# A change to a kernel

A Trainium2 kernel in Tile for eight cores. Each change is traced through the code before it is run; then its result is given, and at the end why.

## The inputs

From the reference program:

~~~python
D_MODEL = 1024
BATCH = 1
SEQ = 512
DEPTH = 2
HEAD_DIM = 64
D_MIX = D_MODEL
DIFF_WIDTH = D_MIX // 2
DIFF_HEADS = DIFF_WIDTH // (2 * HEAD_DIM)
SWA_WIDTH = D_MIX - DIFF_WIDTH
SWA_HEADS = SWA_WIDTH // HEAD_DIM
SWA_KV_HEADS = 2
SWA_GROUP = SWA_HEADS // SWA_KV_HEADS
WINDOW = 128
BLOCK = 128
ROPE_THETA = 10000.0
D_FF = -(-8 * D_MODEL // (3 * 256)) * 256
EPS = 1e-6
NEG = -1e30
DQ_DIFF = DIFF_HEADS * 2 * HEAD_DIM
DK_DIFF = DIFF_HEADS * 2 * HEAD_DIM
DV_DIFF = DIFF_HEADS * 2 * HEAD_DIM
DQ_SWA = SWA_HEADS * HEAD_DIM
DK_SWA = SWA_KV_HEADS * HEAD_DIM
DV_SWA = SWA_KV_HEADS * HEAD_DIM
SPLITS = tuple(np.cumsum([DQ_DIFF, DK_DIFF, DV_DIFF, DQ_SWA, DK_SWA])[:].tolist())
D_IN_PROJ = DQ_DIFF + DK_DIFF + DV_DIFF + DQ_SWA + DK_SWA + DV_SWA
kernel_name = "hymba_diffattn_swa_sink_sandwich_adaln"
_drawn_inputs = setup_float32
def setup_float32(seed: int = 0) -> dict:
    key = jax.random.key(0)
    ks = jax.random.split(key, 20)
    f32 = jnp.float32
    nrm = lambda k, shape, s: jax.random.normal(k, shape, f32) * s
    gain = lambda k, shape: 1.0 + 0.02 * jax.random.normal(k, shape, f32)
    return {
        "x": nrm(ks[0], (BATCH, SEQ, D_MODEL), 1.0),
        "c": nrm(ks[1], (BATCH, D_MODEL), 1.0),
        "ada_w": nrm(ks[2], (DEPTH, D_MODEL, 6 * D_MODEL), 0.5 * D_MODEL ** -0.5),
        "ada_b": nrm(ks[3], (DEPTH, 6 * D_MODEL), 0.02),
        "g_mix_pre": gain(ks[4], (DEPTH, D_MODEL)),
        "g_mix_post": gain(ks[5], (DEPTH, D_MODEL)),
        "g_ffn_pre": gain(ks[6], (DEPTH, D_MODEL)),
        "g_ffn_post": gain(ks[7], (DEPTH, D_MODEL)),
        "w_in": nrm(ks[8], (DEPTH, D_MODEL, D_IN_PROJ), D_MODEL ** -0.5),
        "lambda_q1": nrm(ks[9], (DEPTH, HEAD_DIM), 0.1),
        "lambda_k1": nrm(ks[10], (DEPTH, HEAD_DIM), 0.1),
        "lambda_q2": nrm(ks[11], (DEPTH, HEAD_DIM), 0.1),
        "lambda_k2": nrm(ks[12], (DEPTH, HEAD_DIM), 0.1),
        "subln_g": gain(ks[13], (DEPTH, 2 * HEAD_DIM)),
        "sinks": nrm(ks[14], (DEPTH, SWA_HEADS), 0.5),
        "w_out": nrm(ks[15], (DEPTH, D_MIX, D_MODEL), D_MIX ** -0.5),
        "w_gate": nrm(ks[16], (DEPTH, D_MODEL, D_FF), D_MODEL ** -0.5),
        "w_up": nrm(ks[17], (DEPTH, D_MODEL, D_FF), D_MODEL ** -0.5),
        "w_down": nrm(ks[18], (DEPTH, D_FF, D_MODEL), D_FF ** -0.5),
    }
def setup_float32(seed=0):
    import zlib
    import numpy as np
    out = dict(_drawn_inputs(seed))
    spreads = {}
    factors = {'g_mix_pre': 6.206,
     'g_mix_post': 5.997,
     'g_ffn_pre': 5.162,
     'g_ffn_post': 6.918,
     'lambda_q1': 8.0,
     'lambda_k1': 3.756,
     'lambda_q2': 3.335,
     'lambda_k2': 2.902,
     'subln_g': 6.787,
     'sinks': 8.0}
    for name, (base, spread) in spreads.items():
        noise = np.random.default_rng([zlib.crc32(name.encode()), seed]).standard_normal(out[name].shape)
        drawn = base * np.exp(spread * noise) if base else spread * noise
        out[name] = __import__('jax').numpy.asarray(drawn.astype(out[name].dtype))
    for name, factor in factors.items():
        out[name] = (out[name] * factor).astype(out[name].dtype)
    return out
def setup_inputs():
    return {k: jnp.asarray(v).astype(jnp.bfloat16) for k, v in setup_float32(0).items()}
~~~

## The kernel

This version passes the check below. Parts that the changes do not touch are left out, as marked.

~~~python
import math
import ml_dtypes
import numpy as np
import concourse.bass as bass
import concourse.tile as tile
from concourse import mybir
BF = mybir.dt.bfloat16
F32 = mybir.dt.float32
F16 = mybir.dt.float16
AF = mybir.ActivationFunctionType
ALU = mybir.AluOpType
AX = mybir.AxisListType
ET = mybir.EngineType
ALL = ("core_a", "core_b", "hbm")
GROUPS = [list(range(8))]
L = 2
D = 1024
NEG = 1e30
# ... lines 19 to 27 left out
def _tables():
    bf = ml_dtypes.bfloat16
# ... lines 30 to 34 left out
    rope = np.zeros((8, 128, 4, 64), np.float32)
    for r in range(8):
        rows = 128 * np.arange(4)[:, None] + 16 * r + np.arange(16)[None, :]
        qrows = rows.reshape(4, 2, 8).transpose(1, 0, 2).reshape(-1)
        rows = rows.reshape(-1)
        rope[r, :, 0] = -0.125 * cos[qrows][:, d].T
        rope[r, :, 1] = -0.125 * sin[qrows][:, d].T
# ... lines 42 to 71 stand in the diff
        tc.sbuf_pool(name="act", bufs=1) as ap,
        tc.psum_pool(name="ps", bufs=8) as psp,
        tc.manual_schedule(engines={ET.SP, ET.Activation, ET.PE, ET.DVE, ET.Pool}),
    ):
        def psum(shape=(128, 512), dt=F32):
            return psp.tile(list(shape), dt, name="ps", tag="ps")
        def act(*a, **k):
            return nc.scalar.activation(*a, **k)
        cT = pp.tile([128, 1], BF, name="cT")
# ... lines 81 to 104 stand in the diff
        scr32 = pp.tile([1, 1], F32, name="scr32")
        def gate(src, dt=F16):
            nc.sync.dma_start(out=(scr16 if dt == F16 else scr32)[:], in_=src)
# ... lines 108 to 115 stand in the diff
        def load_wout(l):
# ... lines 117 to 127 stand in the diff
            nc.sync.dma_start(out=t[0:96, 2, :], in_=ins["w_down"][l, 256:352, :])
            wd[l] = t
# ... lines 130 to 137 stand in the diff
        nc.vector.memset(ones_e[:], 1.0 / 128)
        epst = pp.tile([128, 1], F32, name="epst")
        nc.vector.memset(epst[:], 1e-6)
# ... lines 141 to 144 left out
        def warm(n):
            ps = psum()
            for _ in range(n):
                nc.tensor.matmul(ps[:], lhsT=ones_d[:], rhs=junk[:], start=True, stop=True, skip_group_check=True)
# ... lines 149 to 168 left out
        class Mods:
            def __init__(self, l, t0, t1):
                self.l, self.t0, self.t1, self.n = l, t0, t1, t1 - t0
            def part(self):
                l, t0, t1, n = self.l, self.t0, self.t1, self.n
                ps = psum((128, n, 2))
                for t in range(t0, t1):
                    nc.tensor.matmul(
                        ps[:, t - t0, :], lhsT=ada[l][:, 128 * t : 128 * t + 128], rhs=cact[:],
                        start=True, stop=True, skip_group_check=True,
                    )
                self.p = pp.tile([128, n], F32, name=f"mpart{l}_{t0}")
                nc.vector.tensor_reduce(self.p[:], ps[:], axis=AX.X, op=ALU.add)
            def gather(self):
                self.all = pp.tile([128, 8, self.n], F32, name=f"mall{self.l}_{self.t0}")
                with tc.collective(replica_groups=GROUPS, shared_outs=[self.all[:]], sems=1) as cc:
                    inc = cc.remote_dma_broadcast_einops(
                        self.all[:], self.p[:], remote_sem=cc.sems[0], repeat="R p f -> S p R f"
                    )
                    cc.wait_inc(cc.sems[0], inc, acquire=[self.all[:]])
            def total(self):
                l, t0, t1 = self.l, self.t0, self.t1
                m = pp.tile([128, self.n], F32, name=f"mod{l}_{t0}")
# ... lines 192 to 198 stand in the diff
                nc.tensor.matmul(ss[:], lhsT=ones[:], rhs=sq[:, k * n : (k + 1) * n], start=(k == 0), stop=(k == nchunk - 1))
            ln = ap.tile([128, n], F32, name="ln", tag=f"ln{n}", bufs=2)
            act(ln[:], ss[:], AF.Ln, bias=epst[:])
            rs = ap.tile([128, n], F32, name="rs", tag=f"rs{n}", bufs=2)
            act(rs[:], ln[:], AF.Exp, scale=-0.5)
            return rs
        def bc(t, n=32):
            return t.unsqueeze(2).to_broadcast([128, 8, n])
        def bcr(t, n=32):
            return t[:, None, :].to_broadcast([128, 8, n])
        def scale_vec(name, sc, g, plus1):
            t = pp.tile([128, 8], F32, name=name)
            nc.vector.scalar_tensor_tensor(
                t[:], in0=sc, scalar=(1.0 if plus1 else 0.0), in1=g, op0=ALU.add, op1=ALU.mult
            )
            return t
        def big(shape, dt=F32):
            return ap.tile(shape, dt, name="big", tag="big", bufs=6)
# ... lines 217 to 219 left out
        for i, nm in enumerate(["lambda_q1", "lambda_k1", "lambda_q2", "lambda_k2"]):
# ... lines 221 to 224 left out
        for i in range(2):
            nc.gpsimd.dma_start(
                out=sinkv[64 * i : 64 * i + 64, :],
                in_=ins["sinks"][:, i : i + 1].rearrange("l o -> o l").to_broadcast([64, 2]),
            )
        for u in range(2):
# ... lines 231 to 236 stand in the diff
            nc.tensor.transpose(psx[:, k, :], xrow[:, 128 * k : 128 * k + 128], ident[0:64, 0:64])
# ... lines 238 to 244 stand in the diff
        vT = pp.tile([128, 162], F32, name="vT")
        nc.vector.tensor_copy(vT[:], psb[:, 0:162])
        bT = vT[:, 0:96]
        gT = [[vT[:, 96 + 16 * i + 8 * l : 96 + 16 * i + 8 * l + 8] for l in range(L)] for i in range(4)]
# ... lines 249 to 251 left out
        nc.vector.tensor_tensor(
            xr[:].rearrange("p k (f r) -> p f k r", f=2), xT[:],
            rs0[:].rearrange("p (f r) -> p f r", f=2).unsqueeze(2).to_broadcast([128, 2, 8, 32]), op=ALU.mult,
        )
        rot32 = pp.tile([128, 128], F32, name="rot32")
        nc.vector.tensor_copy(rot32[:], rot)
# ... lines 258 to 264 stand in the diff
            b4 = lambda t: t[:, ks].unsqueeze(2).to_broadcast([128, 4, 64])
            nc.vector.tensor_tensor(xr[:, ks], xr[:, ks], b4(A1), op=ALU.mult)
            nc.vector.tensor_tensor(xr[:, ks], xr[:, ks], b4(sh1), op=ALU.add)
            nc.scalar.copy(h[:, ks], xr[:, ks])
# ... lines 269 to 275 stand in the diff
        nc.vector.tensor_reduce(lsum[:], lprod[:].rearrange("p a l e -> p (a l) e"), axis=AX.X, op=ALU.add)
        lexp = pp.tile([128, 4], F32, name="lexp")
        act(lexp[:], lsum[:], AF.Exp)
        nc.vector.tensor_tensor(lv[64:128, :], lexp[64:128, 2:4], lexp[64:128, 0:2], op=ALU.subtract)
        gsubs = pp.tile([128, 2], F32, name="gsubs")
        nsink = pp.tile([128, 2], F32, name="nsink")
        nc.vector.tensor_scalar(nsink[:], sinkv[:], -1.0, None, op0=ALU.mult)
        for l in range(L):
# ... lines 284 to 296 stand in the diff
                    nc.tensor.matmul(Aq[:, t, :], lhsT=w_in[l][k][:, c0 : c0 + 128],
                                     rhs=hx[:, k, :].rearrange("p (j b t) -> p b j t", j=4, b=2),
                                     start=first and i == 0, stop=last and i == len(hs) - 1, skip_group_check=True)
            def k_mm(k, t, first, last):
                for i, hx in enumerate(hs):
                    st, sp = first and i == 0, last and i == len(hs) - 1
                    if t < 4:
                        c0 = 512 + 128 * t
# ... lines 305 to 325 stand in the diff
                return rp
            def rope_c(rp, n, i):
                b = big([128, 8, 64], MT)
                nc.vector.tensor_tensor(b[:, 0:n], rp[:], rb(rope[:, i + 1, :], n), op=ALU.mult)
                return b
            qst = ap.tile([128, 8, 2, 32], DT, name="qst", tag="qst")
            kst = ap.tile([128, 8, 2, 64], DT, name="kst", tag="kst")
# ... lines 333 to 393 stand in the diff
                        incs[i] = cc.remote_dma_broadcast_einops(qa[:], qst[:], remote_sem=cc.sems[0], rearrange="R p S u f -> S p R u f")
# ... lines 395 to 408 stand in the diff
                    (nc.vector.tensor_copy if i == 0 else nc.scalar.copy)(
# ... lines 410 to 422 stand in the diff
                    self.i0 = 0 if unit == 0 else max(0, j - 1)
                    self.nb = j + 1 - self.i0
                    self.nk = 128 * self.nb
# ... lines 426 to 431 left out
                def maxes(self):
                    nk = self.nk
                    self.nm = ap.tile([128, 1], F32, name="nm", bufs=8)
# ... lines 435 to 454 left out
                def transp(self):
                    self.nq = nq = 64 if self.unit == 0 else 128
                    self.PT = psum((128, self.nb, nq))
                    for b in range(self.nb):
                        nc.tensor.matmul(self.PT[:, b, :], lhsT=self.P[:, 128 * b : 128 * b + 128], rhs=self.dg[:, 0:nq], start=True, stop=True, skip_group_check=True)
                def evac(self):
                    pt = ap.tile([128, 256], F16, name="pt", bufs=3)
# ... lines 462 to 487 stand in the diff
                        oa[:].rearrange("p r u j t -> p r (u j t)"), ost[:].rearrange("p r u j t -> p r (u j t)"),
                        remote_sem=cc.sems[0], rearrange="R p S f -> S p R f")
                    cc.wait_inc(cc.sems[0], inc, acquire=[oa[:]])
                oas[f] = oa
            def out_proj(f):
                y = psum((128, 8, 32))
                for dt in range(8):
                    for kc in range(8):
                        u, t = kc // 4, kc % 4
                        nc.tensor.matmul(y[:, dt, :], lhsT=w_out[l][:, kc, 128 * dt : 128 * dt + 128],
                                         rhs=oas[f][:, 2 * t : 2 * t + 2, u].rearrange("p b j t -> p j b t"),
# ... lines 499 to 504 stand in the diff
            for i in range(n + 2):
                if i < n:
                    units[i].maxes()
# ... lines 508 to 512 left out
                if 1 <= i <= n:
                    units[i - 1].transp()
# ... lines 515 to 550 stand in the diff
            def gather_h(f, h2):
                ha = pp.tile([128, 8, 8, 32], F16, name=f"ha{f}", tag=f"ha{f}")
                with tc.collective(replica_groups=GROUPS, shared_outs=[ha[:]], sems=1) as cc:
                    inc = cc.remote_dma_broadcast_einops(ha[:], h2[:], remote_sem=cc.sems[0], repeat="R p c f -> S p R c f")
# ... lines 555 to 565 stand in the diff
                n = fw[ft]
                ps = psum((128, 2, 256))
                for k in range(8):
                    for i, w in enumerate((wg[l], wu[l])):
                        nc.tensor.matmul(ps[0:n, i, :].rearrange("p (r t) -> p r t", r=8), lhsT=w[:, k, 128 * ft : 128 * ft + n],
                                         rhs=has[f][:, :, k, :], start=(k == 0 and i == 0), stop=(k == 7), skip_group_check=True)
                gus[f][ft] = ps
            def glu(f, ft):
                n, ps = fw[ft], gus[f][ft]
                th = big([128, 256])
                act(th[0:n], ps[0:n, 0, :], AF.Tanh, scale=0.5)
                a1 = big([128, 256])
                nc.vector.scalar_tensor_tensor(a1[0:n], in0=th[0:n], scalar=1.0, in1=ps[0:n, 0, :], op0=ALU.add, op1=ALU.mult)
# ... lines 579 to 653 stand in the diff
~~~

## The check

Each version is built for the chip and then run in the instruction-level simulator with its race detector on. The run must end, and the outputs must be finite and agree with the reference within bounds. A version can fail by a data race, a semaphore race, a deadlock, NaN or inf, wrong values, a read of memory that it has not written, or a refusal by the build. The simulator fills memory that was never written with NaN and refuses most reads of bytes that still belong to an earlier tile. Tile gives a tile its slot at its first write; tiles of one tag take their slots in the order in which the code first writes them, while other ready work may be reordered; a deadlock over slots is found when the kernel is built.

## Change 1, to the kernel above

~~~diff
--- before.py
+++ after.py
@@ -42,30 +42,32 @@
         rope[r, :, 2] = cos[rows][:, d].T
         rope[r, :, 3] = sin[rows][:, d].T
     rope = rope.reshape(8 * 128, 256)
-    con = np.zeros((8, 128, 1152), np.float32)
-    con[:, :, 0:128] = np.eye(128)
-    con[:, :, 128:192] = np.eye(128)[:, 0:64] + np.eye(128)[:, 64:128]
+    con = np.zeros((128, 384), np.float32)
+    con[:, 0:128] = np.eye(128)
+    con[:, 128:192] = np.eye(128)[:, 0:64] + np.eye(128)[:, 64:128]
     for m in range(128):
         h, dd = (m // 64) * 64, m % 64
         if dd < 32:
-            con[:, h + dd + 32, 256 + m] = -1.0
+            con[h + dd + 32, 256 + m] = -1.0
         else:
-            con[:, h + dd - 32, 256 + m] = 1.0
+            con[h + dd - 32, 256 + m] = 1.0
+    msk = np.zeros((8, 128, 768), np.float32)
     p = np.arange(128) % 64
     k = np.arange(128)[None, :]
     for r in range(8):
         q = (16 * (p // 8) + 8 * (r % 2) + p % 8)[:, None]
-        con[r, :, 384:512] = np.where(k <= q, NEG, 0.0)
+        msk[r, :, 0:128] = np.where(k <= q, NEG, 0.0)
         tri = np.where(k > q, NEG, 0.0)
-        con[r, :, 512:640] = tri
-        con[r, :, 1024:1152] = tri
-    return rope, con.reshape(8 * 128, 1152).astype(bf)
+        msk[r, :, 128:256] = tri
+        msk[r, :, 640:768] = tri
+    return rope, con.astype(bf), msk.reshape(8 * 128, 768).astype(bf)
 def kernel(tc: tile.TileContext, ins: dict, outs: list) -> None:
     nc = tc.nc
     out = outs[0]
-    rope_np, con_np = _tables()
+    rope_np, con_np, msk_np = _tables()
     rope_d = nc.inline_tensor(rope_np, name="rope_tab")
     con_d = nc.inline_tensor(con_np, name="con_tab")
+    msk_d = nc.inline_tensor(msk_np, name="msk_tab")
     with (
         tc.sbuf_pool(name="wts", bufs=1) as wp,
         tc.sbuf_pool(name="per", bufs=1) as pp,
@@ -81,24 +83,25 @@
         nc.sync.dma_start(out=cT[:], in_=ins["c"][0, :].rearrange("(p o) -> p o", o=1))
         ada = [wp.tile([128, 6144], BF, name=f"ada{l}") for l in range(L)]
         nc.sync.dma_start(out=ada[0][:, 0:2048], in_=ins["ada_w"][0, :, 0:2048])
+        con = pp.tile([128, 384], BF, name="con")
+        nc.sync.dma_start(out=con[:], in_=con_d[:, :])
         rowsA = pp.tile([96, 128], BF, name="rowsA")
-        nc.scalar.dma_start(out=rowsA[:], in_=ins["ada_b"][:, :].rearrange("l (t p) -> (l t) p", p=128))
+        nc.sync.dma_start(out=rowsA[:], in_=ins["ada_b"][:, :].rearrange("l (t p) -> (l t) p", p=128))
         rowsB = pp.tile([66, 128], BF, name="rowsB")
         for i, nm in enumerate(["g_mix_pre", "g_mix_post", "g_ffn_pre", "g_ffn_post"]):
-            nc.scalar.dma_start(
+            nc.sync.dma_start(
                 out=rowsB[16 * i : 16 * i + 16, :], in_=ins[nm][:, :].rearrange("l (t p) -> (l t) p", p=128)
             )
-        nc.scalar.dma_start(out=rowsB[64:66, :], in_=ins["subln_g"][:, :])
+        nc.sync.dma_start(out=rowsB[64:66, :], in_=ins["subln_g"][:, :])
+        pid_p = nc.gpsimd.partition_id()
+        xrow = ap.tile([64, 1024], BF, name="xrow", tag="big", bufs=6)
+        for j in range(4):
+            nc.gpsimd.dma_start(
+                out=xrow[16 * j : 16 * j + 16, :], in_=ins["x"][0, bass.ds(pid_p * 16 + 128 * j, 16), :]
+            )
         pid = nc.sync.partition_id()
-        xrow = pp.tile([64, 1024], BF, name="xrow")
-        for j in range(4):
-            nc.sync.dma_start(
-                out=xrow[16 * j : 16 * j + 16, :], in_=ins["x"][0, bass.ds(pid * 16 + 128 * j, 16), :]
-            )
-        con = pp.tile([128, 1152], BF, name="con")
-        nc.sync.dma_start(out=con[:], in_=con_d[bass.ds(pid * 128, 128), :])
         rope = pp.tile([128, 4, 64], F32, name="rope")
-        nc.sync.dma_start(out=rope[:].rearrange("p a b -> p (a b)"), in_=rope_d[bass.ds(pid * 128, 128), :])
+        msk = pp.tile([128, 768], BF, name="msk")
         lamv = pp.tile([128, 4, 2, 64], BF, name="lamv")
         sinkv = pp.tile([128, 2], BF, name="sinkv")
         scr16 = pp.tile([1, 1], F16, name="scr16")
@@ -108,8 +111,8 @@
         w_in = [[None] * 8 for _ in range(L)]
         w_out = [None] * L
         wg, wu, wd = [None] * L, [None] * L, [None] * L
-        def load_win(l):
-            for k in range(8):
+        def load_win(l, ks=range(8)):
+            for k in ks:
                 t = wp.tile([128, 2304], BF, name=f"win{k}", tag=f"win{k}")
                 nc.sync.dma_start(out=t[:], in_=ins["w_in"][l, 128 * k : 128 * k + 128, :])
                 w_in[l][k] = t
@@ -117,11 +120,10 @@
             t = wp.tile([128, 8, 1024], BF, name=f"wout{l}", tag="wout")
             nc.sync.dma_start(out=t[:], in_=ins["w_out"][l].rearrange("(k p) d -> p k d", p=128))
             w_out[l] = t
-        def load_gu(l):
-            for nm, lst in (("w_gate", wg), ("w_up", wu)):
-                t = wp.tile([128, 8, 352], BF, name=f"{nm}{l}", tag=nm)
-                nc.sync.dma_start(out=t[:], in_=ins[nm][l].rearrange("(k p) f -> p k f", p=128))
-                lst[l] = t
+        def load_one(l, nm, lst):
+            t = wp.tile([128, 8, 352], BF, name=f"{nm}{l}", tag=nm)
+            nc.sync.dma_start(out=t[:], in_=ins[nm][l].rearrange("(k p) f -> p k f", p=128))
+            lst[l] = t
         def load_wd(l):
             t = wp.tile([128, 3, 1024], BF, name=f"wd{l}", tag="wd")
             nc.sync.dma_start(out=t[:, 0:2, :], in_=ins["w_down"][l, 0:256, :].rearrange("(k p) d -> p k d", p=128))
@@ -130,8 +132,8 @@
         ident = con[:, 0:128]
         sel64 = con[:, 128:192]
         rot = con[:, 256:384]
-        m_swa = con[:, 384:640]
-        m_dif = con[:, 640:1152]
+        m_swa = msk[:, 0:256]
+        m_dif = msk[:, 256:768]
         ones_d = pp.tile([128, 128], BF, name="ones_d")
         nc.vector.memset(ones_d[:], 1.0 / 1024)
         ones_e = pp.tile([128, 128], BF, name="ones_e")
@@ -192,7 +194,9 @@
                 nc.vector.tensor_reduce(m[:], self.all[:].rearrange("p r n -> p n r"), axis=AX.X, op=ALU.add)
                 nc.vector.tensor_tensor(m[:], m[:], bT[:, 48 * l + t0 : 48 * l + t1], op=ALU.add)
                 return m
-        def rstd_of(sq, ones, n):
+        def rstd_of(sq, ones, n, wm=0):
+            if wm:
+                warm(wm)
             ss = psum((128, n))
             nchunk = sq.shape[-1] // n
             for k in range(nchunk):
@@ -231,6 +235,8 @@
             nc.gpsimd.memset(qbs[1][u][:], 0.0)
         gate(m0.p[0:1, 0:1], F32)
         load_win(0)
+        nc.sync.dma_start(out=rope[:].rearrange("p a b -> p (a b)"), in_=rope_d[bass.ds(pid * 128, 128), :])
+        nc.sync.dma_start(out=msk[:], in_=msk_d[bass.ds(pid * 128, 128), :])
         nc.sync.dma_start(out=ada[0][:, 2048:6144], in_=ins["ada_w"][0, :, 2048:6144])
         psx = psum((128, 8, 64), BF)
         for k in range(8):
@@ -238,7 +244,7 @@
         psb = psum((128, 512), BF)
         nc.tensor.transpose(psb[:, 0:96], rowsA[:], ident[0:96, 0:96])
         nc.tensor.transpose(psb[:, 96:162], rowsB[:], ident[0:66, 0:66])
-        sq = ap.tile([128, 512], BF, name="sq0")
+        sq = big([128, 512], BF)
         act(sq[:], psx[:].rearrange("p k r -> p (k r)"), AF.Square)
         xT = pp.tile([128, 2, 8, 32], F32, name="xT")
         nc.vector.tensor_copy(xT[:].rearrange("p f k r -> p k f r"), psx[:].rearrange("p k (f r) -> p k f r", f=2))
@@ -258,7 +264,8 @@
         mod = m0.total()
         sh1 = mod[:, 0:8]
         A1 = scale_vec("A1_0", mod[:, 8:16], gT[0][0], True)
-        h = ap.tile([128, 8, 64], F16, name="h", bufs=2)
+        h = ap.tile([128, 9, 64], F16, name="h", bufs=2)
+        nc.gpsimd.memset(h[:, 8], 0.0)
         hlo = ap.tile([128, 8, 64], F16, name="hlo")
         for i in range(2):
             ks = slice(4 * i, 4 * i + 4)
@@ -269,7 +276,7 @@
             nc.vector.tensor_tensor(hlo[:, ks], xr[:, ks], h[:, ks], op=ALU.subtract)
         id16 = pp.tile([128, 128], BF, name="id16")
         nc.vector.tensor_scalar(id16[:], ident, 16.0, None, op0=ALU.mult)
-        lprod = pp.tile([128, 2, 2, 64], F32, name="lprod")
+        lprod = big([128, 2, 2, 64])
         nc.vector.tensor_tensor(lprod[:, 0], lamv[:, 0], lamv[:, 1], op=ALU.mult)
         nc.vector.tensor_tensor(lprod[:, 1], lamv[:, 2], lamv[:, 3], op=ALU.mult)
         lsum = pp.tile([128, 4], F32, name="lsum")
@@ -284,13 +291,13 @@
             li = 0.8 - 0.6 * math.exp(-0.3 * l)
             nc.vector.tensor_scalar(lv[64:128, l : l + 1], lv[64:128, l : l + 1], -li, None, op0=ALU.add)
             nc.vector.tensor_scalar(gsubs[:, l : l + 1], gsub[l], 1.0 - li, None, op0=ALU.mult)
-        m0r, m1 = Mods(0, 16, 48), Mods(1, 0, 48)
+        m0r, m1a, m1b = Mods(0, 16, 48), Mods(1, 0, 16), Mods(1, 16, 48)
         fw = [128, 128, 96]
         for l in range(L):
             hs = [h, hlo] if l == 0 else [h]
             DT = F32 if l == 0 else F16
             rotm = rot32[:] if l == 0 else rot
-            Aq, Bk, V0, V1 = psum((128, 8, 64)), psum((128, 6, 64)), psum((64, 512)), psum((64, 128))
+            Aq, Bk, V0, V1 = psum((128, 8, 64)), psum((128, 6, 64)), psum(), psum((128, 128))
             def q_mm(k, t, first, last):
                 c0 = 128 * t if t < 4 else 1536 + 128 * (t - 4)
                 for i, hx in enumerate(hs):
@@ -305,21 +312,28 @@
                         nc.tensor.matmul(Bk[:, t, :], lhsT=w_in[l][k][:, c0 : c0 + 128], rhs=hx[:, k, :],
                                          start=st, stop=sp, skip_group_check=True)
                     else:
-                        v = t - 4
-                        for p0 in (0, 64):
-                            nc.tensor.matmul(Bk[p0 : p0 + 64, t, :], lhsT=w_in[l][k][:, 2048 + 64 * v : 2112 + 64 * v],
-                                             rhs=hx[:, k, :], start=False, stop=sp, skip_group_check=True)
+                        nc.tensor.matmul(Bk[:, t, :], lhsT=wks[:, k, t - 4, :, :].rearrange("p a e -> p (a e)"), rhs=hx[:, k, :],
+                                         start=st, stop=sp, skip_group_check=True)
+            hflat = h[:].rearrange("p k r -> p (k r)")
             def v_mm(k):
-                nc.tensor.matmul(V0[:], lhsT=h[:, k, :], rhs=w_in[l][k][:, 1024:1536], start=(k == 0), stop=(k == 7))
-                nc.tensor.matmul(V1[:], lhsT=h[:, k, :], rhs=w_in[l][k][:, 2176:2304], start=(k == 0), stop=(k == 7))
+                lh = hflat[:, 64 * k : 64 * k + 128]
+                nc.tensor.matmul(V0[:], lhsT=lh, rhs=w_in[l][k][:, 1024:1536], start=(k == 0), stop=(k == 7))
+                nc.tensor.matmul(V1[:], lhsT=lh, rhs=w_in[l][k][:, 2176:2304], start=(k == 0), stop=(k == 7))
+            wks = ap.tile([128, 8, 2, 2, 64], BF, name="wks")
+            for k in range(8):
+                nc.gpsimd.tensor_copy(
+                    wks[:, k], w_in[l][k][:, 2048:2176].rearrange("p (v e) -> p v e", v=2).unsqueeze(2).to_broadcast([128, 2, 2, 64])
+                )
             rb = lambda t, n: t[:, None, :].to_broadcast([128, n, 64])
             MT = F32 if l == 0 else F16
-            def rope_a(src, n, i):
-                raw = ap.tile([128, 8, 64], DT, name="raw", tag="raw", bufs=2)
+            def rope_raw(src, n):
+                raw = big([128, 8, 64], DT)
                 nc.scalar.copy(raw[:, 0:n], src[:])
+                return raw
+            def rope_a(src, n, i, eng=nc.vector):
                 a = big([128, 8, 64], MT)
-                nc.vector.tensor_tensor(a[:, 0:n], src[:], rb(rope[:, i, :], n), op=ALU.mult)
-                return raw, a
+                eng.tensor_tensor(a[:, 0:n], src[:, 0:n], rb(rope[:, i, :], n), op=ALU.mult)
+                return a
             def rope_b(raw, n, i):
                 rp = psum((128, n, 64))
                 nc.tensor.matmul(rp[:], lhsT=rotm, rhs=raw[:, 0:n], start=True, stop=True)
@@ -333,61 +347,71 @@
             vst = ap.tile([64, 8, 192], F16, name="vst")
             qa = pp.tile([128, 8, 2, 32], DT, name=f"qa{l}")
             ka = pp.tile([128, 8, 2, 64], DT, name=f"ka{l}")
-            va = pp.tile([128, 4, 192], F16, name=f"va{l}")
+            va = pp.tile([128, 4, 256], F16, name="va", tag="va")
             def q_add(a, b):
                 for u in range(2):
                     v = lambda t: t[:, 4 * u : 4 * u + 4, :].rearrange("p h (b r) -> p (h b) r", b=2)
                     nc.vector.tensor_tensor(qst[:, :, u, :], v(a), v(b), op=ALU.add)
             def k_add(a, b):
-                for u, n0, n in ((0, 0, 4), (1, 4, 2)):
-                    g = 8 // n
-                    v = lambda t: t[:, n0 : n0 + n, :].unsqueeze(2).to_broadcast([128, n, g, 64])
-                    nc.vector.tensor_tensor(kst[:, :, u, :].rearrange("p (a g) r -> p a g r", g=g), v(a), v(b), op=ALU.add)
+                kd = lambda t: t[:, 0:4, :].unsqueeze(2)
+                ko = kst[:, :, 0, :].rearrange("p (a g) r -> p a g r", g=2)
+                nc.vector.tensor_tensor(ko[:, :, 0:1], kd(a), kd(b), op=ALU.add)
+                nc.scalar.copy(ko[:, :, 1:2], ko[:, :, 0:1])
+                v = lambda t: t[:, 4:6, :].unsqueeze(2).to_broadcast([128, 2, 4, 64])
+                nc.vector.tensor_tensor(kst[:, :, 1, :].rearrange("p (a g) r -> p a g r", g=4), v(a), v(b), op=ALU.add)
             def v_out():
                 nc.scalar.copy(
                     vst[:, :, 0:128].rearrange("p (h m) e -> p h m e", m=2),
-                    V0[:].rearrange("p (h e) -> p h e", h=4).unsqueeze(2).to_broadcast([64, 4, 2, 128]),
+                    V0[0:64, :].rearrange("p (h e) -> p h e", h=4).unsqueeze(2).to_broadcast([64, 4, 2, 128]),
                 )
                 nc.scalar.copy(
                     vst[:, :, 128:192].rearrange("p (v g) e -> p v g e", v=2),
-                    V1[:].rearrange("p (v e) -> p v e", v=2).unsqueeze(2).to_broadcast([64, 2, 4, 64]),
+                    V1[0:64, :].rearrange("p (v e) -> p v e", v=2).unsqueeze(2).to_broadcast([64, 2, 4, 64]),
                 )
             if l == 0:
                 for k in range(8):
+                    for t in range(6):
+                        k_mm(k, t, k == 0 and t == 0, k == 7)
+                    if k == 7:
+                        v_mm(k)
                     for t in range(8):
                         q_mm(k, t, k == 0 and t == 0, k == 7)
-                    for t in range(6):
+                    if k < 7:
+                        v_mm(k)
+                rk = rope_raw(Bk, 6)
+                ka_ = rope_a(Bk, 6, 2)
+                pk = rope_b(rk, 6, 2)
+                rq = rope_raw(Aq, 8)
+                kb_ = rope_c(pk, 6, 2)
+                pq = rope_b(rq, 8, 0)
+                qa_ = rope_a(rq, 8, 0, nc.gpsimd)
+                k_add(ka_, kb_)
+                q_add(qa_, rope_c(pq, 8, 0))
+                v_out()
+                m0r.part()
+            else:
+                for t in range(6):
+                    for k in range(8):
                         k_mm(k, t, k == 0 and t == 0, k == 7)
-                    v_mm(k)
-                rq, qa_ = rope_a(Aq, 8, 0)
-                rk, ka_ = rope_a(Bk, 6, 2)
-                v_out()
-                pq = rope_b(rq, 8, 0)
-                pk = rope_b(rk, 6, 2)
-                q_add(qa_, rope_c(pq, 8, 0))
-                k_add(ka_, rope_c(pk, 6, 2))
-                m0r.part()
-                order = (2, 0, 1)
-            else:
+                rk = rope_raw(Bk, 6)
+                ka_ = rope_a(Bk, 6, 2)
                 for t in range(8):
                     for k in range(8):
                         q_mm(k, t, k == 0 and t == 0, k == 7)
-                rq, qa_ = rope_a(Aq, 8, 0)
-                for t in range(6):
-                    for k in range(8):
-                        k_mm(k, t, k == 0 and t == 0, k == 7)
-                pq = rope_b(rq, 8, 0)
-                rk, ka_ = rope_a(Bk, 6, 2)
+                    if t == 3:
+                        pk = rope_b(rk, 6, 2)
+                k_add(ka_, rope_c(pk, 6, 2))
+                rq = rope_raw(Aq, 8)
+                qa_ = rope_a(Aq, 8, 0)
+                for k in range(8):
+                    v_mm(k)
+                    if k == 2:
+                        pq = rope_b(rq, 8, 0)
                 q_add(qa_, rope_c(pq, 8, 0))
-                for k in range(4):
-                    v_mm(k)
-                pk = rope_b(rk, 6, 2)
-                for k in range(4, 8):
-                    v_mm(k)
-                k_add(ka_, rope_c(pk, 6, 2))
                 v_out()
-                order = (0, 1, 2)
-            with tc.collective(replica_groups=GROUPS, shared_outs=[qa[:], ka[:], va[:]], sems=3) as cc:
+                m1b.part()
+            order = (1, 0, 2)
+            with tc.collective(replica_groups=GROUPS, shared_outs=[qa[:], ka[:], va[:, :, 0:192]], sems=3) as cc:
                 incs = {}
                 for i in order:
                     if i == 0:
@@ -395,14 +419,20 @@
                     elif i == 1:
                         incs[i] = cc.remote_dma_broadcast_einops(ka[:], kst[:], remote_sem=cc.sems[1], rearrange="R p S u f -> S p R u f")
                     else:
-                        incs[i] = cc.remote_dma_broadcast_einops(va[:], vst[:], remote_sem=cc.sems[2], rearrange="R (j p) S e -> S (R p) j e", sizes=dict(p=16, S=8))
+                        incs[i] = cc.remote_dma_broadcast_einops(va[:, :, 0:192], vst[:], remote_sem=cc.sems[2], rearrange="R (j p) S e -> S (R p) j e", sizes=dict(p=16, S=8))
                 for i in order:
-                    cc.wait_inc(cc.sems[i], incs[i], acquire=[(qa, ka, va)[i][:]])
+                    cc.wait_inc(cc.sems[i], incs[i], acquire=[(qa[:], ka[:], va[:, :, 0:192])[i]])
+            if l == 1:
+                m1b.gather()
+                gate(ka[0:1, 0, 0, 0:1])
+                load_one(1, "w_gate", wg)
+                load_one(1, "w_up", wu)
+                load_wd(1)
             if l == 0:
                 m0r.gather()
                 gate(ka[0:1, 0, 0, 0:1], F32)
                 load_wout(0)
-                load_gu(0)
+                load_one(0, "w_gate", wg)
             qb = qbs[l]
             for u in range(2):
                 for i in range(2):
@@ -410,13 +440,16 @@
                         qb[u][64 * i : 64 * i + 64, :, 64 * i : 64 * i + 64].rearrange("p j (r t) -> p j r t", t=8),
                         qa[64 * i : 64 * i + 64, :, u, :].rearrange("p r (j t) -> p j r t", j=4),
                     )
+            nc.gpsimd.tensor_copy(va[:, :, 192:256], va[:, :, 128:192])
             kv = [ka[:, :, u, :].rearrange("p r (j t) -> p j r t", j=4) for u in range(2)]
             tsw = []
             for j in range(4):
                 t = pp.tile([128, 257], F32, name=f"tsw{j}", tag=f"tsw{j}")
                 nc.gpsimd.tensor_copy(t[:, 256:257], nsink[:, l : l + 1])
                 tsw.append(t)
-            O = [psum((128, 2, 2, 64)) for _ in range(2)]
+            O = [psum((128, 384)) for _ in range(2)]
+            Od = [o[:, 0:128].rearrange("p (j q) -> p j q", j=2) for o in O]
+            Os = [o[:, 128:384].rearrange("p (j q) -> p j q", j=2) for o in O]
             class Unit:
                 def __init__(self, unit, j):
                     self.unit, self.j = unit, j
@@ -462,26 +495,33 @@
                     self.pt = pt[:, 0 : self.nb * self.nq].rearrange("p (b q) -> p b q", b=self.nb)
                     nc.scalar.copy(self.pt, self.PT[:])
                 def av(self):
-                    o = O[self.j // 2][:, self.unit, self.j % 2, :]
+                    u, j = self.unit, self.j
+                    o = (Od, Os)[u][j // 2][:, j % 2, :]
                     for b in range(self.nb):
-                        st, sp = b == 0, b == self.nb - 1
-                        if self.unit == 0:
-                            nc.tensor.matmul(o, lhsT=va[:, b, 0:128], rhs=self.pt[:, b, :], start=st, stop=sp, skip_group_check=True)
-                        else:
-                            for i in range(2):
-                                nc.tensor.matmul(o[64 * i : 64 * i + 64, :], lhsT=va[:, self.i0 + b, 128:192], rhs=self.pt[:, b, 64 * i : 64 * i + 64], start=st, stop=sp, skip_group_check=True)
-            osts, oas = [None, None], [None, None]
-            def sub_norm(f):
-                od, os_ = O[f][:, 0], O[f][:, 1]
+                        nc.tensor.matmul(o, lhsT=va[:, self.i0 + b, 128 * u : 128 * u + 128], rhs=self.pt[:, b, :],
+                                         start=(b == 0), stop=(b == self.nb - 1), skip_group_check=True)
+            oas, subs = [None, None], [None, None]
+            perm = lambda t: t.rearrange("p j (s t) -> p s j t", t=8)
+            def sub_a(f):
                 sqc = ap.tile([128, 128], BF, name="sqc", bufs=2)
-                act(sqc[:], od.rearrange("p j r -> p (j r)"), AF.Square)
+                act(sqc[:], Od[f].rearrange("p j r -> p (j r)"), AF.Square)
+                ss = psum((128, 128))
+                nc.tensor.matmul(ss[:], lhsT=ones_e[:], rhs=sqc[:], start=True, stop=True)
+                subs[f] = [ss]
+            def sub_b(f):
                 tmp = ap.tile([128, 2, 64], F32, name="odg", bufs=2)
-                nc.vector.tensor_scalar(tmp[:], od, gsubs[:, l : l + 1], None, op0=ALU.mult)
-                rs = rstd_of(sqc, ones_e, 128)
+                nc.vector.tensor_scalar(tmp[:], Od[f], gsubs[:, l : l + 1], None, op0=ALU.mult)
+                ln = ap.tile([128, 128], F32, name="ln", tag="ln128", bufs=2)
+                act(ln[:], subs[f][0][:], AF.Ln, bias=epst[:])
+                rs = ap.tile([128, 128], F32, name="rs", tag="rs128", bufs=2)
+                act(rs[:], ln[:], AF.Exp, scale=-0.5)
                 ost = ap.tile([128, 8, 2, 2, 8], F16, name="ost", bufs=2)
-                perm = lambda t: t.rearrange("p j (s t) -> p s j t", t=8)
+                for i in range(2):
+                    nc.scalar.copy(ost[64 * i : 64 * i + 64, :, 1], perm(Os[f][64 * i : 64 * i + 64, :, 64 * i : 64 * i + 64]))
+                subs[f] = (tmp, rs, ost)
+            def sub_c(f):
+                tmp, rs, ost = subs[f]
                 nc.vector.tensor_tensor(ost[:, :, 0], perm(tmp[:]), perm(rs[:].rearrange("p (j r) -> p j r", j=2)), op=ALU.mult)
-                nc.scalar.copy(ost[:, :, 1], perm(os_))
                 oa = pp.tile([128, 8, 2, 2, 8], F16, name=f"oa{f}", tag=f"oa{f}")
                 with tc.collective(replica_groups=GROUPS, shared_outs=[oa[:]], sems=1) as cc:
                     inc = cc.remote_dma_broadcast_einops(
@@ -499,6 +539,7 @@
                                          start=(kc == 0 and dt == 0), stop=(kc == 7), skip_group_check=True)
                 return y
             units = [Unit(u, j) for u, j in ((0, 0), (0, 1), (1, 0), (1, 1), (0, 2), (0, 3), (1, 2), (1, 3))]
+            wps = {}
             n = len(units)
             units[0].scores()
             units[1].scores()
@@ -515,36 +556,44 @@
                     units[i - 1].evac()
                 if 2 <= i:
                     units[i - 2].av()
+                if i == 5:
+                    sub_a(0)
                 if i == 6:
-                    sub_norm(0)
+                    sub_b(0)
+                if i == 7:
+                    sub_c(0)
+                if i == 8:
+                    sub_a(1)
             if l == 0:
                 mr = m0r.total()
-                gt1, sh2, sc2, gt2 = mr[:, 0:8], mr[:, 8:16], mr[:, 16:24], mr[:, 24:32]
             else:
-                gt1, sh2, sc2, gt2 = mod1[:, 16:24], mod1[:, 24:32], mod1[:, 32:40], mod1[:, 40:48]
+                mr = m1b.total()
+            gt1, sh2, sc2, gt2 = mr[:, 0:8], mr[:, 8:16], mr[:, 16:24], mr[:, 24:32]
             G1 = scale_vec(f"G1_{l}", gt1, gT[1][l], False)
             A2 = scale_vec(f"A2_{l}", sc2, gT[2][l], True)
             G2 = scale_vec(f"G2_{l}", gt2, gT[3][l], False)
+            sub_b(1)
+            sub_c(1)
             y0 = out_proj(0)
-            sub_norm(1)
             if l == 0:
                 gate(oas[1][0:1, 0, 0, 0, 0:1])
-                load_wd(0)
-                nc.sync.dma_start(out=ada[1][:], in_=ins["ada_w"][1, :, :])
-            def post_norm(f, y, gg, dst=None):
-                sq = ap.tile([128, 256], BF, name="sqh", bufs=3)
+                load_one(0, "w_up", wu)
+            def post_norm(x, y, gg, dst=None, wm=0):
+                w = y.shape[-1]
+                sq = ap.tile([128, 8 * w], BF, name="sqh", tag=f"sqh{w}", bufs=3)
                 act(sq[:], y[:].rearrange("p k r -> p (k r)"), AF.Square)
-                t = big([128, 8, 32])
-                nc.vector.tensor_tensor(t[:], y[:], bc(gg), op=ALU.mult)
-                rs = rstd_of(sq, ones_d, 32)
-                nc.vector.tensor_tensor(t[:], t[:], bcr(rs), op=ALU.mult)
-                nc.vector.tensor_tensor(xT[:, f] if dst is None else dst, xT[:, f], t[:], op=ALU.add)
-            def norm_mod(f, A, B, dst):
-                sq = ap.tile([128, 256], BF, name="sqh", bufs=3)
+                t = big([128, 8, w])
+                nc.vector.tensor_tensor(t[:], y[:], bc(gg, w), op=ALU.mult)
+                rs = rstd_of(sq, ones_d, w, wm)
+                nc.vector.tensor_tensor(t[:], t[:], bcr(rs, w), op=ALU.mult)
+                nc.vector.tensor_tensor(x if dst is None else dst, x, t[:], op=ALU.add)
+            def norm_mod(f, A, B, dst, wm=0):
+                w = 32
+                sq = ap.tile([128, 256], BF, name="sqh", tag="sqh32", bufs=3)
                 act(sq[:], xT[:, f].rearrange("p k r -> p (k r)"), AF.Square)
                 t = big([128, 8, 32])
                 nc.vector.tensor_tensor(t[:], xT[:, f], bc(A), op=ALU.mult)
-                rs = rstd_of(sq, ones_d, 32)
+                rs = rstd_of(sq, ones_d, w, wm)
                 nc.vector.tensor_tensor(t[:], t[:], bcr(rs), op=ALU.mult)
                 nc.vector.tensor_tensor(dst, t[:], bc(B), op=ALU.add)
             has = [None, None]
@@ -555,11 +604,14 @@
                     cc.wait_inc(cc.sems[0], inc, acquire=[ha[:]])
                 has[f] = ha
             h2s = [ap.tile([128, 8, 32], F16, name="h2", bufs=2) for _ in range(2)]
-            post_norm(0, y0, G1)
-            norm_mod(0, A2, sh2, h2s[0])
+            post_norm(xT[:, 0], y0, G1)
+            norm_mod(0, A2, sh2, h2s[0][:])
             gather_h(0, h2s[0])
+            if l == 0:
+                gate(has[0][0:1, 0, 0, 0:1])
+                load_wd(0)
             y1 = out_proj(1)
-            post_norm(1, y1, G1)
+            post_norm(xT[:, 1], y1, G1, wm=3)
             acts = [[None] * 3 for _ in range(2)]
             gus = [[None] * 3 for _ in range(2)]
             def gate_up(f, ft):
@@ -579,75 +631,101 @@
                 a2 = ap.tile([128, 256], F16, name="a2", bufs=6)
                 nc.vector.scalar_tensor_tensor(a2[0:n], in0=a1[0:n], scalar=0.5 / 16, in1=ps[0:n, 1, :], op0=ALU.mult, op1=ALU.mult)
                 acts[f][ft] = a2
-            gate_up(0, 2)
-            norm_mod(1, A2, sh2, h2s[1])
+            norm_mod(1, A2, sh2, h2s[1][:], wm=3)
             gather_h(1, h2s[1])
             if l == 0:
                 gate(has[1][0:1, 0, 0, 0:1])
-                load_win(1)
-            gate_up(0, 0)
-            gate_up(0, 1)
-            if l == 0:
-                m1.part()
-                m1.gather()
-            glu(0, 2)
-            glu(0, 0)
-            glu(0, 1)
+                nc.sync.dma_start(out=ada[1][:, 0:2048], in_=ins["ada_w"][1, :, 0:2048])
+                load_win(1, range(7))
+            for ft in (2, 0, 1):
+                gate_up(0, ft)
+                glu(0, ft)
             for ft in (2, 0, 1):
                 gate_up(1, ft)
                 glu(1, ft)
+                if l == 0 and ft == 0:
+                    m1a.part()
+                    m1a.gather()
             nc.scalar.preload_act_table_set("natural_log_exp_and_others")
             if l == 0:
-                mod1 = m1.total()
-            yas = [None, None]
-            def down(f):
-                yst = ap.tile([128, 8, 8, 32], F16, name=f"yst{f}", tag=f"yst{f}")
-                for d2 in range(4):
-                    yp = psum((128, 2, 256))
+                mod1a = m1a.total()
+            pieces = [(0, 0, 32), (1, 0, 32)] if l == 0 else [(0, 0, 32), (1, 0, 16), (1, 16, 16)]
+            def down(i):
+                f, r0, rn = pieces[i]
+                yst = ap.tile([128, 8, 8, rn], F16, name=f"yst{l}_{i}", tag=f"yst{i}")
+                c = 64 // rn
+                for d in range(8 // c):
+                    yp = psum((128, c, 8 * rn))
                     for ft in (2, 0, 1):
-                        for i in range(2):
-                            dt = 2 * d2 + i
-                            nc.tensor.matmul(yp[:, i, :], lhsT=wd[l][0 : fw[ft], ft, 128 * dt : 128 * dt + 128], rhs=acts[f][ft][0 : fw[ft], :],
-                                             start=(ft == 2 and i == 0), stop=(ft == 1), skip_group_check=True)
-                    eng = nc.vector.tensor_copy if d2 % 2 == 0 else nc.scalar.copy
-                    eng(yst[:, :, 2 * d2 : 2 * d2 + 2, :].rearrange("p s c r -> p c s r"), yp[:].rearrange("p c (s r) -> p c s r", s=8))
-                ya = pp.tile([128, 8, 8, 32], F16, name=f"ya{f}", tag=f"ya{f}")
-                with tc.collective(replica_groups=GROUPS, shared_outs=[ya[:]], sems=1) as cc:
-                    inc = cc.remote_dma_broadcast_einops(ya[:], yst[:], remote_sem=cc.sems[0], rearrange="R p S c f -> S p R c f")
-                    cc.wait_inc(cc.sems[0], inc, acquire=[ya[:]])
-                yas[f] = ya
-            def reduce_y(f):
-                y = psum((128, 8, 32))
+                        for i2 in range(c):
+                            dt = c * d + i2
+                            nc.tensor.matmul(
+                                yp[:, i2, :].rearrange("p (s r) -> p s r", s=8),
+                                lhsT=wd[l][0 : fw[ft], ft, 128 * dt : 128 * dt + 128],
+                                rhs=acts[f][ft][0 : fw[ft], :].rearrange("p (s r) -> p s r", s=8)[:, :, r0 : r0 + rn],
+                                start=(ft == 2 and i2 == 0), stop=(ft == 1), skip_group_check=True)
+                    eng = nc.vector.tensor_copy if d % 2 == 0 else nc.scalar.copy
+                    eng(yst[:, :, c * d : c * d + c, :].rearrange("p s c r -> p c s r"), yp[:].rearrange("p c (s r) -> p c s r", s=8))
+                return yst
+            def reduce_y(i):
+                rn = pieces[i][2]
+                y = psum((128, 8, rn))
                 for r in range(8):
-                    nc.tensor.matmul(y[:], lhsT=id16[:], rhs=yas[f][:, r], start=(r == 0), stop=(r == 7))
+                    nc.tensor.matmul(y[:], lhsT=id16[:], rhs=yas[i][:, r], start=(r == 0), stop=(r == 7))
                 return y
-            down(0)
-            down(1)
+            ysts = [down(i) for i in range(len(pieces))]
+            yas = [pp.tile([128, 8, 8, p[2]], F16, name=f"ya{l}_{i}", tag=f"ya{i}") for i, p in enumerate(pieces)]
+            with tc.collective(replica_groups=GROUPS, shared_outs=[t[:] for t in yas], sems=len(pieces)) as cc:
+                incs = [
+                    cc.remote_dma_broadcast_einops(ya[:], yst[:], remote_sem=sem, rearrange="R p S c f -> S p R c f")
+                    for ya, yst, sem in zip(yas, ysts, cc.sems)
+                ]
+                for ya, inc, sem in zip(yas, incs, cc.sems):
+                    cc.wait_inc(sem, inc, acquire=[ya[:]])
+            xs = [xT[:, f, :, r0 : r0 + rn] for f, r0, rn in pieces]
             if l == 0:
                 gate(yas[1][0:1, 0, 0, 0:1])
+                load_win(1, [7])
+                nc.sync.dma_start(out=ada[1][:, 2048:6144], in_=ins["ada_w"][1, :, 2048:6144])
                 load_wout(1)
-                load_gu(1)
-                load_wd(1)
-                h = ap.tile([128, 8, 64], F16, name="h", bufs=2)
-                A1 = scale_vec("A1_1", mod1[:, 8:16], gT[0][1], True)
-            for f in range(2):
-                y = reduce_y(f)
-                if l == 0:
-                    post_norm(f, y, G2)
-                    norm_mod(f, A1, mod1[:, 0:8], h[:, :, 32 * f : 32 * f + 32])
-                    continue
-                xo = ap.tile([128, 8, 32], BF, name="xo", bufs=2)
-                post_norm(f, y, G2, dst=xo[:])
-                pso = psum((32, 1024), BF)
+                h = ap.tile([128, 9, 64], F16, name="h", bufs=2)
+                nc.gpsimd.memset(h[:, 8], 0.0)
+                A1 = scale_vec("A1_1", mod1a[:, 8:16], gT[0][1], True)
+                hd = lambda f: h[:, 0:8, 32 * f : 32 * f + 32]
+                y = reduce_y(0)
+                post_norm(xs[0], y, G2, wm=2)
+                y = reduce_y(1)
+                norm_mod(0, A1, mod1a[:, 0:8], hd(0), wm=2)
+                post_norm(xs[1], y, G2, wm=3)
+                norm_mod(1, A1, mod1a[:, 0:8], hd(1), wm=4)
+                warm(4)
+                continue
+            xos, fins = [None] * 3, [None] * 3
+            def emit(i):
+                rn = pieces[i][2]
+                pso = psum((rn, 1024), BF)
                 for k in range(8):
-                    nc.tensor.transpose(pso[:, 128 * k : 128 * k + 128], xo[:, k, :], ident)
-                orow = big([32, 1024], BF)
+                    nc.tensor.transpose(pso[:, 128 * k : 128 * k + 128], xos[i][:, k, :], ident)
+                orow = big([rn, 1024], BF)
                 nc.vector.tensor_copy(orow[:, 0:512], pso[:, 0:512])
                 nc.scalar.copy(orow[:, 512:1024], pso[:, 512:1024])
-                fin = pp.tile([128, 2, 1024], BF, name=f"fin{f}", tag=f"ya{f}")
+                nj, j0 = rn // 16, (0, 2, 3)[i]
+                fin = pp.tile([128, nj, 1024], BF, name=f"fin{i}", tag=f"ya{i}")
                 with tc.collective(replica_groups=GROUPS, shared_outs=[fin[:]], sems=1) as cc:
                     inc = cc.remote_dma_broadcast_einops(fin[:], orow[:], remote_sem=cc.sems[0], repeat="R (j p) f -> S (R p) j f", sizes=dict(p=16, S=8))
                     cc.wait_inc(cc.sems[0], inc, acquire=[fin[:]])
                 nc.sync.dma_start(
-                    out=out[0].rearrange("(j q) d -> q j d", q=128)[:, 2 * f : 2 * f + 2, :], in_=fin[:]
+                    out=out[0].rearrange("(j q) d -> q j d", q=128)[:, j0 : j0 + nj, :], in_=fin[:]
                 )
+            def last_norm(i, y, wm):
+                xos[i] = ap.tile([128, 8, pieces[i][2]], BF, name=f"xo{i}")
+                post_norm(xs[i], y, G2, dst=xos[i][:], wm=wm)
+            y = reduce_y(0)
+            last_norm(0, y, 2)
+            y = reduce_y(1)
+            emit(0)
+            last_norm(1, y, 2)
+            y = reduce_y(2)
+            emit(1)
+            last_norm(2, y, 2)
+            emit(2)
~~~

### Trace

1. Hunk by hunk.
 - Tables: `con` shrinks to 384 columns, and `msk` [8,128,768] becomes its own inline tensor.
 - Loads: vectors move to the SP queue. `xrow` takes tag "big" through the Pool queue with `pid_p`. `rope` and `msk` load after `load_win(0)`.
 - Loaders: `load_win(l, ks)`, and `load_one` in place of `load_gu`.
 - `rstd_of` gains `wm`; `sq0` and `lprod` move to "big".
 - `h` grows to nine chunks; `m1` splits into `m1a` and `m1b`.
 - V0 and V1 span 128 partitions; `wks` is new; the rope helpers, `k_add` and `va` (256 columns) change.
 - The O bank layout, `av`, and `sub_a/b/c` change.
 - Norms take a width. `down` and `reduce_y` go by pieces, with tags yst{i} and ya{i}. The output goes out in three pieces.

2. Tables. The old `m_swa = con[:, 384:640]` maps to `msk[:, 0:256]`, with 384:512 at 0:128 and 512:640 at 128:256. The old `m_dif = con[:, 640:1152]` maps to 256:768. The triangle at 1024:1152 is offset 384 inside it, hence 256+384=640, and the code writes `msk[r, :, 640:768]`. `con` no longer depends on the core, and `con_d[:, :]` is 128 by 384. All agree.

3. Are the partition ids used on the right queue? `pid_p` comes from `nc.gpsimd` and feeds only gpsimd DMAs. `pid` comes from `nc.sync` and feeds only the rope and msk loads. Both loads come before the first printed uses in the layer loop, under the same tile names.

4. Does the ninth chunk cover the wider V read? `lh = hflat[:, 64 * k : 64 * k + 128]`: k=0 reads 0:128, k=4 reads 256:384, k=7 reads 448:576. The tile has 9*64=576 columns, and `nc.gpsimd.memset(h[:, 8], 0.0)` fills 512:576. In layer 1 a second `h` gets the same memset, and `hd` fills chunks 0 to 7. V rows 64 to 127 hold products of wrong pairs, but `V0[0:64, :]` and `V1[0:64, :]` are all that `v_out` reads.

5. `wks`. The copy gives `wks[:, k]` as [v, a, e], with a a repeat of two; the matmul flattens (a e) for v=t-4, so both 64-row halves receive head v, as the two old matmuls did. Both operands of the Pool copy are in SBUF. Bk's start is true only at k=0, t=0, i=0. It clears the bits of the whole bank, so t=4 and t=5 overwrite first and then add. Bk takes 6*64*4=1536 bytes, one bank.

6. Rope. In layer 0 `rope_a(rq, 8, 0, nc.gpsimd)` could be a Pool read of PSUM, which the Trainium skill's PSUM page forbids. Its `src` is `rq`, the SBUF tile from `rope_raw`, so it is legal. `rope_a(Bk, ...)` runs on the vector engine.
 Slots of "big" in layer 0, in write order: rk, ka_, rq, kb_, qa_, and the q product. That is six at most, and the earlier xrow, sq0 and lprod have readers that come before. The largest is 2048 bytes, as is xrow.

7. `k_add`: `ko[:, :, 0:1]` is [128,4,1,64] and is written by the vector engine; `nc.scalar.copy` then fills slot 1 of each pair. Heads 4:6 broadcast to 2 by 4. All eight slots of both units are written before the broadcast of `kst`.

8. `va`. Remote writes cover 0:192 and the acquire names the same slice. `nc.gpsimd.tensor_copy(va[:, :, 192:256], va[:, :, 128:192])` follows the wait, so `va[:, i0+b, 128:256]` is complete at `av`. Can a peer write layer 1's `va` into the one slot while this core still reads layer 0's? The tile is named in `shared_outs`, and the collective carries ready signals that peers wait for. The last layer 0 reader, `av` at i=9, lies long before the layer 1 collective. The partial slice in `shared_outs` is a new form; no printed line shows it refused.

9. O banks. `psum((128, 384))` is 1536 bytes, with Od at 0:128 and Os at 128:384. Each `av` finishes its b loop before another group starts, so a later start clears bits of finished groups only and the data stays. In unit 1, lhsT holds V twice and rhs has 128 queries. Rows 64i read with columns 64i, as in `Os[f][64 * i : 64 * i + 64, :, 64 * i : 64 * i + 64]`, give the old values; the off-diagonal part is finite and unread.

10. Are the sub stages late enough? `av` of unit i-2 runs at trip i. Units 0 and 1 (Od[0]) finish at i=2 and 3, units 2 and 3 at 4 and 5; `sub_a(0)` is at 5 and `sub_b(0)` at 6. Units 4 and 5 finish at 6 and 7, so `sub_a(1)` at 8 reads complete Od[1]. Unit 7 writes Os[1] at i=9, and `sub_b(1)` stands after the loop. At i=8 and 9 the ACT read and the PE write share a bank but also a tensor, and Tile orders same-bank pairs of engines within a tensor.

11. PSUM slots. Layer 0 projection: Bk, V0, V1, Aq, pk, pq and the `m0r` part make seven. In layer 1 Bk, Aq, pk, V0, V1, pq and `m1b` make seven. In the attention loop two O, one ss and one PT leave four for scores; the score issue lines are left out. Two are issued before the loop, and the old `sub_norm` also took one ss. Each `warm` tile ends at its own matmuls.

12. Modulation. `m1a` covers columns t 0 to 16, from `ada[1][:, 0:2048]`, loaded after the `has[1]` gate and before `m1a.part()`. `m1b` covers 16 to 48 from 2048:6144, loaded after the `yas[1]` gate and before layer 1. `mr` has 32 columns, so gt1 at 0:8 is right in both layers. `mod1a[:, 8:16]` is the scale.

13. Weights. In layer 0 wg loads after ka, wu after oas[1], wd after has[0]; all precede their first use in code order. In layer 1 the three load after ka; w_in[1][7] is loaded before the layer 1 `wks`. No gate waits on a tile whose producer needs a load behind that gate.

14. Pieces. rn=32: c=2, four d trips. rn=16: c=4, two trips; yp is c*8*rn=512 floats either way. start holds at ft=2, i2=0 only, so the other chunks overwrite on clear bits. The rhs slice [:, :, 16:32] matches `xT[:, 1, :, 16:32]`. yst and ya agree in shape.

15. Output. Rows of x run 16 per j, so the pieces hold j 0–1, 2 and 3, matching `(0, 2, 3)[i]` and `nj`. `fin` reuses ya{i}: 4096, 2048 and 2048 bytes fit. `emit(0)` follows `reduce_y(0)`, the last reader of ya0. The transposes write unit-step runs of 128 BF elements, an even length as the Trainium skill's PSUM page asks.

16. Space: gone are, among others, xrow 2048, sq0, lprod and two raw tiles of 2048; new are, among others, wks 4096, yst2 and ya2. Growth is small.

17. Weighing. Nothing found fails on every schedule. The riskiest new access is the layer 1 remote write into the shared `va` slot and the read of columns 192:256; `shared_outs=[..., va[:, :, 0:192]]` with the wait, and the Pool copy after it, close it. Residual doubt lies in the partial shared slice and the unseen score lines. The forecast is a pass.

Verdict before the run: it passes the check (chance of passing: 83 in 100).

### Result

The version passed the check.

## Why change 1 passed

A near version read memory that it had not written, or went out of bounds:

~~~text
concourse.bass_interp.WorkerFailure: Worker process crashed during simulation: 1 (exit code 1), 2 (exit code 1), 3 (exit code 1), 4 (exit code 1), 5 (exit code 1), 6 (exit code 1), 7 (exit code 1), 8 (exit code 1)
Worker 1 raised ValueError: xrow_125: access pattern [[16384, 4], [1, 16384]] at element offset 0, with 2-byte elements, spans bytes [0, 32768) of each partition, counted from the tensor's first byte there, but the tensor's bytes there are [0, 2048). On trn2 a run past the end does not wrap into the next partition: it lands on whatever is allocated after the tensor in the same one. Keep the access inside the tensor, or allocate one tensor that covers the whole range
[cut]
~~~

From that version to this one:

~~~diff
--- before.py
+++ after.py
@@ -87,17 +87,18 @@
         nc.sync.dma_start(out=con[:], in_=con_d[:, :])
         rowsA = pp.tile([96, 128], BF, name="rowsA")
-        nc.gpsimd.dma_start(out=rowsA[:], in_=ins["ada_b"][:, :].rearrange("l (t p) -> (l t) p", p=128))
+        nc.sync.dma_start(out=rowsA[:], in_=ins["ada_b"][:, :].rearrange("l (t p) -> (l t) p", p=128))
         rowsB = pp.tile([66, 128], BF, name="rowsB")
         for i, nm in enumerate(["g_mix_pre", "g_mix_post", "g_ffn_pre", "g_ffn_post"]):
-            nc.gpsimd.dma_start(
+            nc.sync.dma_start(
                 out=rowsB[16 * i : 16 * i + 16, :], in_=ins[nm][:, :].rearrange("l (t p) -> (l t) p", p=128)
             )
-        nc.gpsimd.dma_start(out=rowsB[64:66, :], in_=ins["subln_g"][:, :])
+        nc.sync.dma_start(out=rowsB[64:66, :], in_=ins["subln_g"][:, :])
+        pid_p = nc.gpsimd.partition_id()
+        xrow = ap.tile([64, 1024], BF, name="xrow", tag="big", bufs=6)
+        for j in range(4):
+            nc.gpsimd.dma_start(
+                out=xrow[16 * j : 16 * j + 16, :], in_=ins["x"][0, bass.ds(pid_p * 16 + 128 * j, 16), :]
+            )
         pid = nc.sync.partition_id()
-        xrow = ap.tile([64, 1024], BF, name="xrow", tag="big", bufs=6)
-        nc.sync.dma_start(
-            out=xrow[:].rearrange("(j p) d -> j p d", p=16).unsqueeze(1),
-            in_=ins["x"][0].rearrange("(j r p) d -> j r p d", r=8, p=16)[:, bass.ds(pid, 1)],
-        )
         rope = pp.tile([128, 4, 64], F32, name="rope")
         msk = pp.tile([128, 768], BF, name="msk")
~~~

The near version broke where `xrow` is loaded. The passing version writes four slices, `out=xrow[16 * j : 16 * j + 16, :]`. Each takes its 16 partitions from dim 0 and then runs 1024 elements (2048 bytes), the tensor's full row.

The near version made one DMA with `xrow[:].rearrange("(j p) d -> j p d", p=16).unsqueeze(1)`. There dim 0 is `j`, with a step of 16 rows (16 × 1024 = 16384 elements), and `p` is a later dim. The message prints that pattern with `p` and `d` merged into one run, `[[16384, 4], [1, 16384]]`: 16384 elements of 2 bytes span 32768 bytes of a partition, while the tensor has 2048.

The deciding rule is in the Trainium skill's pages on DMA and SBUF: partitions come from dim 0 alone, and later dims run on inside one partition. The message reports its effect: a run past the end does not wrap into the next partition. The DMA page says such a pattern builds and runs but mis-addresses on trn2; the simulator stops it instead. The kernel before the change already used four slices, on `nc.sync`. This change moves them to `nc.gpsimd` with `pid_p` and keeps that form. The near diff also moves the row loads from Pool to SP and the `xrow` load from SP to Pool, which the message does not concern.

The trace in hindsight. The forecast rests mainly on steps 4, 8 and 9, whose counts (576 columns of `h`, the 0:192 acquire before the Pool copy, 1536 bytes per O bank) recount correctly. For the `xrow` load, step 3 tested only the queue of `pid_p`; no step tested the shape of the `xrow` destination, the risk that the near version shows. The pass settles for the simulator the doubt in step 8 and step 17 about the partial slice in `shared_outs`. Step 11 left the score lines open because they are left out; the pass shows that the build found no slot deadlock.

To carry over. When an SBUF load is regrouped or moved to another queue, check that each DMA's SBUF side steps partitions only in dim 0; a view such as `(j p) d -> j p d` needs separate DMAs, one per `j`, or the blocking done on the DRAM side.
